# A change to a kernel

A Trainium2 kernel in raw Bass. Each change is traced through the code before it is run; then its result is given, and at the end why.

## The inputs

From the reference program:

~~~python
D_MODEL = 2048
BATCH = 1
SEQ = 256
DEPTH = 1
D_MIX = D_MODEL
SSD_WIDTH = D_MIX // 2
ATT_WIDTH = D_MIX - SSD_WIDTH
SSD_HEAD_DIM = 64
SSD_HEADS = SSD_WIDTH // SSD_HEAD_DIM
SSD_GROUPS = 2
SSD_STATE = 128
SSD_CHUNK = 128
CONV_WIDTH = 4
CONV_CH = SSD_WIDTH + 2 * SSD_GROUPS * SSD_STATE
ATT_HEAD_DIM = 64
ATT_HEADS = ATT_WIDTH // ATT_HEAD_DIM
ATT_KV_HEADS = 4
ATT_GROUP = ATT_HEADS // ATT_KV_HEADS
KV_WIDTH = ATT_KV_HEADS * ATT_HEAD_DIM
CMP_BLOCK = 32
CMP_STRIDE = 16
CMP_HIDDEN = 256
SEL_BLOCK = 64
N_SELECT = 16
WINDOW = 512
Q_BLOCK = 128
N_BRANCH = 3
ROPE_THETA = 500000.0
ROPE_DIM = ATT_HEAD_DIM // 4
D_FF = -((-8 * D_MODEL) // (3 * 256)) * 256
NORM_EPS = 1e-6
NEG_INF = -1e30
FORCE_SCORE = 1e4
IN_WIDTHS = (SSD_WIDTH, CONV_CH, SSD_HEADS, ATT_WIDTH, KV_WIDTH, KV_WIDTH, KV_WIDTH, KV_WIDTH, KV_WIDTH, KV_WIDTH, ATT_HEADS * N_BRANCH)
D_IN = sum(IN_WIDTHS)
A_HEAD_DIM = 128
A_WIDTH = D_MODEL // 2
A_HEADS = A_WIDTH // A_HEAD_DIM
A_CHUNK = 64
def setup_inputs(seed=0):
    out = dict(first_inputs(seed))
    for name, value in second_inputs(seed + 1).items():
        if name != "x":
            out[name + "_2"] = value
    return out
def setup_inputs(seed=0):
    import zlib
    import numpy as np
    out = dict(_drawn_inputs(seed))
    spreads = {}
    factors = {'conv_b': 3.892,
     'cmp_pe_k': 8.0,
     'b_fox_f_2': 6.386,
     'hgrn_norm_w_2': 6.011,
     'norm_mix_post_2': 3.464,
     'norm_ffn_pre_2': 3.327,
     'norm_ffn_post_2': 4.973}
    for name, (base, spread) in spreads.items():
        noise = np.random.default_rng([zlib.crc32(name.encode()), seed]).standard_normal(out[name].shape)
        drawn = base * np.exp(spread * noise) if base else spread * noise
        out[name] = jnp.asarray(drawn.astype(out[name].dtype))
    for name, factor in factors.items():
        out[name] = (out[name] * factor).astype(out[name].dtype)
    return out
~~~

## The kernel

This version passes the check below. Parts that the changes do not touch are left out, as marked.

~~~python
import numpy as np
import concourse.bass as bass
from concourse import mybir
from contextlib import ExitStack
P = 128
D = 2048
T = 256
KT = D // P
CH = 512
FF = 5632
NCH = FF // CH
GROUPS = [(0, 4), (4, 8), (8, 11)]
# ... lines 13 to 16 left out
LEVELS = [64, 32, 16, 8, 4, 2, 1]
# ... lines 18 to 29 left out
class Engine:
    def __init__(self, sem):
        self.sem, self.n, self.queue, self.seen = sem, 0, [], {}
    def do(self, fn, inc=True):
# ... lines 34 to 36 left out
    def wait(self, *marks):
        for m in marks:
            if m is not None and self.seen.get(m[0].name, 0) < m[1]:
                self.seen[m[0].name] = m[1]
                self.queue.append((m, None))
    def last(self):
        return (self.sem, self.n) if self.n else None
    def play(self, eng):
        for fn, inc in self.queue:
            if inc is None:
                eng.wait_ge(fn[0], fn[1])
            else:
                ins = fn(eng)
                if inc:
                    ins.then_inc(self.sem, 1)
def build(nc, ins, out, tap=None):
# ... lines 53 to 58 left out
    MUL, ADD, SUB, MAX, MIN = ALU.mult, ALU.add, ALU.subtract, ALU.max, ALU.min
    ctx = ExitStack()
    with ctx:
# ... lines 62 to 71 left out
        scr = sb("scr", [P, 2, D])
        cst = sb("cst", [P, NCST])
        sm = sb("sm", [P, 1280])
        RB = sb("RB", [P, T])
        WN = (nc.sbuf_bytes_remaining // 4 - 64) // 2 * 2
        with nc.sbuf_tensor("W", [P, WN], F) as Wt:
# ... lines 78 to 81 left out
        def C(name, rows=P):
            o, w = OFF[name]
            return cst[0:rows, o:o + w]
        V = Engine(sem("s_dve"))
        A = Engine(sem("s_act"))
        E = Engine(sem("s_pe"))
        S = Engine(sem("s_sp"))
# ... lines 89 to 91 left out
        s_bc = sem("s_bc")
        s_out = sem("s_out")
        s_k = sem("s_k")
        s_keep = sem("s_keep")
        def W_(o, *shape):
            n = int(np.prod(shape))
            ap = W[:, o:o + n]
            if len(shape) == 2:
                return ap.rearrange("p (a b) -> p a b", a=shape[0])
            if len(shape) == 3:
                return ap.rearrange("p (a b c) -> p a b c", a=shape[0], b=shape[1])
            if len(shape) == 4:
                return ap.rearrange("p (a b c d) -> p a b c d", a=shape[0], b=shape[1], c=shape[2])
            return ap
# ... lines 106 to 114 left out
        def bc(ap, axis, shape):
            return ap.unsqueeze(axis).to_broadcast(shape)
        def act(o, i, f=ACT.Copy, w=(), own=True, **kw):
            A.wait(*w)
            if own:
                A.wait(A.last())
            return A.do(lambda e: e.activation(o, i, f, **kw))
        def tt(o, a, b, op, w=(), own=True):
            V.wait(*w)
            if own:
                V.wait(V.last())
            return V.do(lambda e: e.tensor_tensor(o, a, b, op))
# ... lines 127 to 131 left out
        def stt(o, a, s, b, op0, op1, w=(), own=True):
            V.wait(*w, V.last() if own else None)
            return V.do(lambda e: e.scalar_tensor_tensor(out=o, in0=a, scalar=s, in1=b, op0=op0, op1=op1))
# ... lines 135 to 137 left out
        def vcopy(o, a, w=()):
            V.wait(*w, V.last())
            return V.do(lambda e: e.tensor_copy(o, a))
        def mm(o, l, r, start=True, stop=True, inc=False, w=(), skip=False):
            E.wait(*w)
            return E.do(lambda e: e.matmul(o, l, r, start=start, stop=stop, skip_group_check=skip), inc)
        def tp(o, i, inc=False, w=()):
            E.wait(*w)
            k = i.shape[0]
            return E.do(lambda e: e.transpose(o, i, C("ident")[0:k, 0:k]), inc)
        class Banks:
            def __init__(self):
                self.free, self.busy, self.at = [[] for _ in range(4)], [False] * 4, 0
            def get(self):
                for _ in range(4):
                    i = self.at
                    self.at = (self.at + 1) % 4
                    if not self.busy[i]:
                        break
                else:
                    raise AssertionError("no bank")
                self.busy[i] = True
                E.wait(*self.free[i])
                return i
            def ap(self, i):
                return ps[:, 4 + i, :]
            def put(self, i, *marks):
                self.busy[i] = False
                self.free[i] = list(marks)
        B = Banks()
        def fence():
            marks = [V.last(), A.last(), E.last()]
            for e in (V, A, E):
                e.wait(*marks)
        items = []
        def item(name, src, kind, ks, ncols, opnd="x", rawonly=False):
            items.append(dict(name=name, src=src, kind=kind, ks=ks, nc=ncols, op=opnd, raw=rawonly))
        def kpairs(a, b):
            return [[k, k + 1] for k in range(a, b, 2)]
        w_in1, w_n1, cmp1, w_outd, gu1, dn1 = (ins[n] for n in ("w_in1", "w_n1", "cmp1", "w_out1", "gu1", "dn1"))
        names = ["k", "q0", "q1", "v", "c", "x0", "x1", "x2", "z0", "z1"]
        kinds = dict(k="feat", q="feat", v="tok", c="feat", x="feat", z="tok")
        for n, nm in enumerate(names):
# ... lines 181 to 187 stand in the diff
            item(f"1oa{c}", w_outd[c][4:8], "tok", kpairs(0, 8), CH, "h")
        for c in range(4):
            item(f"1os{c}", w_outd[c][0:4], "tok", kpairs(8, 16), CH, "h")
        def ffn_items(b, gu, dn):
            for g, (c0, c1) in enumerate(GROUPS):
                for c in range(c0, c1):
# ... lines 194 to 201 left out
        for n, nm in enumerate(names):
# ... lines 203 to 213 left out
        for it in items:
# ... lines 215 to 218 left out
        def pump_dma(upto=10 ** 9):
            while state["dma"] < min(len(units), upto):
                j = state["dma"]
                if j >= NRAW:
# ... lines 223 to 225 left out
                    S.wait(*old["freed"])
                u = units[j]
                slot = j % NRAW
                S.queue.append((lambda e, u=u, slot=slot: e.dma_start(raw[:, slot, 0:u["n"]], u["src"]).then_inc(s_raw[slot], 16), False))
# ... lines 230 to 250 left out
        pair_free = [[], []]
        opnd_ready = {"x": [None] * KT, "h": [None] * KT}
        opnds = {"x": (xhi, xlo), "h": (hhi, hlo)}
        later = []
        def due(n):
            for t in [t for t in later if t[0] <= n]:
                later.remove(t)
# ... lines 258 to 264 stand in the diff
            hi_t, lo_t = opnds[it["op"]]
            nU = len(it["ks"])
            ncol = it["nc"]
            for ui in range(nU):
                gi = it["first"] + ui
# ... lines 270 to 272 left out
                if ui == 0:
                    E.wait(*pair_free[pair])
                if it["raw"]:
                    E.wait(u["landed"])
                    w4 = raw[:, gi % NRAW, 0:u["n"]].rearrange("p (k n) -> p k n", n=ncol)
                    kv = 0 if it["name"] == "1mk" else 1
                    for kk, k in enumerate(u["ks"]):
                        for ht in range(2):
                            last = mm(banks[0][:, ht * 60:ht * 60 + 60], w4[:, kk, ht * 128:ht * 128 + 128],
                                      flat[:, kv, k, :], start=(k == 0 and ht == 0), stop=(k == 15),
                                      inc=(kk == len(u["ks"]) - 1 and ht == 1), skip=True,
# ... lines 284 to 286 left out
                else:
                    E.wait(u["hi"])
# ... lines 289 to 292 left out
                    for kk, k in enumerate(u["ks"]):
                        E.wait(*(opnd_ready[it["op"]][k] or ()))
                        f0 = ui == 0 and kk == 0
                        l0 = ui == nU - 1 and kk == nk - 1
                        if it["kind"] == "tok":
                            for tb in range(2):
# ... lines 299 to 303 left out
                                last = mm(o, xh_, wl[:, kk, :], start=False, stop=l0, w=(u["lo"],),
                                          inc=(kk == nk - 1 and tb == 1))
                        else:
                            for ct in range(4):
                                o = banks[ct // 2][:, (ct % 2) * 256:(ct % 2) * 256 + 256]
                                wh_ = wh[:, kk, ct * 128:ct * 128 + 128]
                                wl_ = wl[:, kk, ct * 128:ct * 128 + 128]
                                mm(o, wh_, hi_t[:, k, :], start=(f0 and ct % 2 == 0), stop=False, skip=True)
                                mm(o, wh_, lo_t[:, k, :], start=False, stop=False, skip=True)
                                last = mm(o, wl_, hi_t[:, k, :], start=False, stop=l0, skip=True, w=(u["lo"],),
                                          inc=(kk == nk - 1 and ct == 3))
# ... lines 315 to 330 stand in the diff
        def flush():
# ... lines 332 to 337 stand in the diff
        junk = W_(WN - 512, 512)
        ones = C("OS")[:, 0:128]
        class Row:
            def __init__(self, width, chunks):
                self.width, self.parts, self.rs, self.m = width, small(2, chunks), small(2), None
            def add(self, tb, c, src, w):
                self.m = act(junk[:, 0:src.shape[1]], src, ACT.Square, accum_out=self.parts[:, tb, c:c + 1], w=w)
            def finish(self):
                p, r = self.parts, self.rs
                m = self.m
                if p.shape[2] > 1:
                    m = vdo(lambda e: e.reduce_sum(r, p, AX), w=(m,))
                else:
                    m = vcopy(r, p[:, :, 0], w=(m,))
                m = ts(r, r, 1.0 / self.width, EPS, MUL, ADD, w=(m,))
                m = act(r, r, ACT.Sqrt, w=(m,))
                self.m = vdo(lambda e: e.reciprocal(r, r), w=(m,))
                return self.m
        RB2 = RB[:, :].unsqueeze(1).to_broadcast([P, 2, T])
# ... lines 357 to 367 left out
        def evac_split(dst, k, pb, m, wcols, prior):
            hi_t, lo_t = opnds[dst]
            A.wait(*prior)
            V.wait(*prior)
# ... lines 372 to 382 left out
        def tiles_T(dst, k, col, marks, wcols=None, prior=(), src=scr):
            b = B.get()
            pb = B.ap(b)
            for j in range(2):
                for tb in range(2):
                    m = tp(pb[:, j * 256 + tb * 128:j * 256 + tb * 128 + 128], src[:, tb, col + j * 128:col + j * 128 + 128],
                           inc=(j == 1 and tb == 1), w=marks)
            ms = evac_split(dst, k, pb, m, wcols, prior)
            B.put(b, *ms)
            return m
        G = W_(8192, 2, CH)
        Hb = W_(8192 + 1024, 2, CH)
# ... lines 395 to 418 stand in the diff
                    for j in range(0, 4, 2):
                        fst["h_free"] = tiles_T("h", 4 * (c - g0) + j, j * 128, (ms[-1],), prior=(fst.get("down"),), src=Hb)
                later.append((pe_units[0] + 2, transposes))
                return ms
            def ev_down(it, banks, last):
                c = int(it["name"].split("_")[1])
                g = int(it["name"][3])
                fst["down"] = last
                ms = []
                for tb in range(2):
                    o = dst[:, tb, c * CH:c * CH + CH]
                    if g == 0 and not acc_first:
                        ms.append(act(o, banks[tb], w=(last,)))
                    else:
                        ms.append(tt(o, o, banks[tb], ADD, w=(last, A.last() if g == 1 and not acc_first else None)))
                if g == 2:
                    done(c, ms[-1])
# ... lines 436 to 442 stand in the diff
        qr = W_(2048, 8, T)
        kr = W_(4096, 4, T)
        vt = W_(5120, 2, CH)
        xT = W_(6144, 12, T)
        sz = W_(9216, 2, 1024)
        kraw = W_(11264, 4, T)
        ckv = W_(12288, 4, T)
        flat = W_(13312, 2, 16, 60)
        hid = W_(15232, 2, 2, 60)
        hrep = W_(15472, 2, 240)
        BD = W_(15952, 2, CH)
# ... lines 454 to 463 stand in the diff
        aa = small(2, 16)
        zsum = small(24, 4)
        mnx = small(24, 4)
        mx16 = small(16)
        wgt = small(16)
# ... lines 469 to 471 left out
        R1 = {}
        def ev_feat(dst, row, scale=None):
            def ev(it, banks, last):
                n = int(it["name"][-1]) if it["name"][-1].isdigit() else 0
                ms = []
                for b in range(2):
                    o = dst[:, n * 4 + 2 * b:n * 4 + 2 * b + 2, :]
                    pv = banks[b].rearrange("p (a b) -> p a b", a=2)
                    if scale is None:
                        ms.append(tt(o, pv, RB2, MUL, w=(last, R1["RB"])))
                    else:
                        ms.append(stt(o, pv, scale, RB2, MUL, MUL, w=(last, R1["RB"])))
                R1[it["name"]] = ms[-1]
                return ms
            return ev
# ... lines 487 to 504 left out
        def rope(src, dst, ntile, ready):
            pend = None
            for t in list(range(0, ntile, 2)) + [None]:
                if pend is not None:
                    b, m, p = pend
                    rv = RT[:, 0:512].rearrange("p (a b) -> p a b", a=2)
                    tt(dst[:, p:p + 2, :], src[:, p:p + 2, :], bc(C("cos"), 1, [P, 2, T]), MUL, w=ready)
                    m = tt(rv, B.ap(b).rearrange("p (a b) -> p a b", a=2), bc(C("sin"), 1, [P, 2, T]), MUL, w=(m,), own=False)
                    B.put(b, m)
                    R1["rope"] = tt(dst[:, p:p + 2, :], dst[:, p:p + 2, :], rv, ADD)
                if t is not None:
                    b = B.get()
                    m = mm(B.ap(b), C("perm"), src[:, t:t + 2, :].rearrange("p a b -> p (a b)"), inc=True, w=ready)
                    pend = (b, m, t)
                yield
        def attend(tasks):
# ... lines 521 to 523 left out
            for i in range(n + 4):
# ... lines 525 to 529 left out
                if 1 <= i < n + 1:
                    t = tasks[i - 1]
                    Kn, nh = t["Kn"], t["nh"]
                    mk = C("cm")[:, 256 - Kn:256]
# ... lines 534 to 537 left out
                        V.do(lambda e, r=r, pb=pb, mn=mn, mk=mk, Kn=Kn, sc=t["scale"], SXt=SXt: e.tensor_tensor_reduce(
                            out=SXt[:, r * Kn:r * Kn + Kn], in0=pb[:, r * Kn:r * Kn + Kn], in1=mk, scale=-sc, scalar=3e38,
                            op0=ADD, op1=MIN, accum_out=mn[:, r:r + 1]))
                    B.put(t["sb_"], V.last())
                    A.wait(V.last(), pm_free[i % 2])
                    for r in range(nh):
                        sx = act(PMs[i % 2][:, r * Kn:r * Kn + Kn], SXt[:, r * Kn:r * Kn + Kn], ACT.Exp, scale=-1.0,
                                 bias=mn[:, r:r + 1], accum_out=zs[:, r:r + 1], own=False)
# ... lines 546 to 550 left out
                if 3 <= i < n + 3:
# ... lines 552 to 555 left out
                    E.wait(t["pt"])
# ... lines 557 to 564 left out
                if i < n:
                    t = tasks[i]
                    t["sb_"] = B.get()
                    t["sm"] = t["scores"](B.ap(t["sb_"]))
                yield
# ... lines 570 to 577 stand in the diff
                Kn, p0 = 128 * (tb + 1), (g % 2) * 64
                nb = tb + 1
                def scores(pb):
                    for r in range(nh):
                        m = mm(pb[:, r * Kn:r * Kn + Kn], qr[p0:p0 + 64, (g // 2) * 4 + r0 + r, tb * 128:tb * 128 + 128],
                               kr[p0:p0 + 64, br * 2 + g // 2, 0:Kn], inc=(r == nh - 1))
# ... lines 584 to 619 left out
        def compressed():
# ... lines 621 to 644 left out
            for tb in range(2):
# ... lines 646 to 680 left out
                for gp in range(2):
                    b = B.get()
                    pb = B.ap(b)
                    mo = mm(pb, PTs[0][0:120, gp * 128:gp * 128 + 128], BD[0:120, gp, :], inc=True, w=(m, mbd))
                    rt = RT[:, 0:512].rearrange("p (h d) -> p h d", h=8)
                    m2 = tt(rt, pb.rearrange("p (h d) -> p h d", h=8), bc(t16a[:, 8 * gp:8 * gp + 8], 2, [P, 8, 64]), MUL, w=(mo, mw))
                    B.put(b, m2)
                    tt(att_o(tb, gp), att_o(tb, gp), rt, ADD, w=(m2,))
# ... lines 689 to 706 stand in the diff
            R1[it["name"]] = m
            return [m]
        def ev_v(it, banks, last):
            ms = [act(vt[:, tb, :], banks[tb], w=(last, rowA.m), scale=rowA.rs[:, tb:tb + 1]) for tb in range(2)]
            R1[it["name"]] = ms[-1]
            return ms
        def ev_g1(it, banks, last):
# ... lines 714 to 722 left out
            R1["1g"] = V.last()
            R1["1ga"] = A.last()
            return ms
        def ev_conv(it, banks, last):
            n = int(it["name"][-1])
# ... lines 728 to 749 stand in the diff
            ms = [act(sz[:, tb, n * 512:n * 512 + 512], banks[tb], ACT.Silu, w=(last, rowA.m), scale=rowA.rs[:, tb:tb + 1]) for tb in range(2)]
            R1[it["name"]] = ms[-1]
            return ms
        xs = W_(2048, 2, 1024)
        xd = W_(11264, 2, 1024)
        ys = W_(13312, 2, 1024)
# ... lines 756 to 765 stand in the diff
            for k in range(0, 8, 2):
# ... lines 767 to 774 stand in the diff
                    pb = B.ap(b)
                    for j in range(4):
                        m = tp(pb[:, j * 128:j * 128 + 128], xT[:, 4 * q + j, tb * 128:tb * 128 + 128], inc=(j == 3), w=(R1["1x2"],))
                    a = act(xs[:, tb, q * 512:q * 512 + 512], pb, w=(m,))
                    B.put(b, a)
# ... lines 780 to 784 left out
            mb = act(Bt, pb[:, 0:256], w=(m,))
            B.put(b, mb)
            for tb in range(2):
                mx = tt(xd[:, tb, :].rearrange("p (h d) -> p h d", h=16), xs[:, tb, :].rearrange("p (h d) -> p h d", h=16),
# ... lines 789 to 813 left out
            pb = B.ap(b)
            for c in range(2):
                for g in range(2):
                    m = mm(pb[:, (2 * c + g) * 128:(2 * c + g) * 128 + 128], xT[:, 8 + g, c * 128:c * 128 + 128],
                           xT[:, 10 + g, c * 128:c * 128 + 128], inc=(c == 1 and g == 1))
# ... lines 819 to 866 stand in the diff
        ak = W_(S0 + 4096, 8, T)
        ai = W_(S0 + 6144, 2, 1024)
        AM = W_(S0 + 8192, 8, 128)
        A2 = W_(S0 + 9216, 4, 128)
        DD = W_(S0 + 9728, 4, T)
        QE = W_(S0 + 10752, 4, T)
        KE = W_(S0 + 11776, 4, T)
# ... lines 874 to 876 left out
        def lower_bounds():
# ... lines 878 to 887 left out
            A.wait(m)
        def ev_af(it, banks, last):
# ... lines 890 to 896 left out
            mk = act(ab[:, t:t + 4, :], ab[:, t:t + 4, :], ACT.Sigmoid)
            for t in range(n * 4, n * 4 + 4):
                ts(ak[:, t, :], ak[:, t, :], lbt[:, 1, t:t + 1], None, MUL, w=(mk,))
                act(ab[:, t, :], ab[:, t, :], ACT.Ln, scale=lbt[:, 1, t:t + 1], bias=lbt[:, 0, t:t + 1], w=(mk,))
                V.wait(A.last())
# ... lines 902 to 924 left out
        def hgrn():
            E.wait(R1["2ai1"])
            for hg in range(2):
                h0 = 4 * hg
# ... lines 929 to 932 left out
                seq = [0, 128] + LEVELS
                mE = None
                def decay(m_):
                    nb = T // (2 * m_)
                    bv = ab[:, h0:h0 + 4, :].rearrange("p h (n s m) -> p (h n) s m", s=2, m=m_)
                    dv = DD.rearrange("p h (n s m) -> p (h n) s m", s=2, m=m_)
                    anc = bv[:, :, 0, m_ - 1].unsqueeze(2).to_broadcast([P, 4 * nb, m_])
# ... lines 940 to 955 stand in the diff
                        for r in range(4):
                            m = mm(pb[:, r * 128:r * 128 + 128], kl[:, r, 0:128], ql[:, r, 128:256], inc=(r == 3), w=(me,))
                    else:
                        bs = [B.get(), B.get()]
                        for c in range(2):
                            pb = B.ap(bs[c])
                            for r in range(4):
                                m = mm(pb[:, r * 128:r * 128 + 128], kl[:, r, c * 128:c * 128 + 128], ql[:, r, c * 128:c * 128 + 128],
                                       inc=(r == 3 and c == 1), w=(me,))
# ... lines 965 to 970 stand in the diff
                        lix = 0 if m_ == 0 else 1 + LEVELS.index(m_)
                        mask = C("lev")[:, lix * 128:lix * 128 + 128].bitcast(I32)
                        for c in range(2):
                            pb = B.ap(bs[c])
                            B.put(bs[c], vdo(lambda e, c=c, pb=pb, mask=mask: e.copy_predicated(
# ... lines 976 to 979 left out
                for c in range(2):
# ... lines 981 to 983 left out
                    for r in range(4):
                        hd = h0 + r
                        o = pb[:, r * 128:r * 128 + 128]
                        m = mm(o, AM[:, 4 * c + r, :], ai[:, c, hd * 128:hd * 128 + 128], start=True, stop=(c == 0), w=(ma,),
                               inc=(r == 3 and c == 0))
# ... lines 989 to 1023 left out
        def fox():
            nonlocal SXt, PMs, PTs
            SXt, PMs, PTs = foxw[0], foxw[1:3], foxw[3:5]
            E.wait(R1["2bv1"], R1["2bk1"])
            A.wait(R1["oa"])
            V.wait(A.last())
# ... lines 1030 to 1092 left out
        def ev_acc(dst, add, row=None):
            def ev(it, banks, last):
                n = int(it["name"][-1])
                ms = []
                for tb in range(2):
                    o = dst[:, tb, n * 512:n * 512 + 512]
                    ms.append(tt(o, o, banks[tb], ADD, w=(last,)) if add else act(o, banks[tb], w=(last,)))
                    if row is not None:
                        row.add(tb, n, o, (ms[-1],))
                R1["acc"] = ms[-1]
                if add:
                    V.wait(ms[-1])
                return ms
            return ev
# ... lines 1107 to 1114 left out
        def chunk_T(n, m, row, wname, src=h, delay=1, prior=None):
            def go():
                for tb in range(2):
                    row.add(tb, n, src[:, tb, n * 512:n * 512 + 512], (m,))
                for j in range(0, 4, 2):
                    tiles_T("x", 4 * n + j, n * 512 + j * 128, (m,), wcols=lambda k: C(wname)[:, k:k + 1] if isinstance(wname, str) else wname[:, k:k + 1],
                            prior=(prior or m,), src=src)
                if n == 3:
                    row.finish()
            if delay:
                later.append((pe_units[0] + delay, go))
            else:
                go()
        rowA, rowS, rowF, rowX, rowY, rowP, rowZ = Row(D, 4), Row(1024, 2), Row(D, 4), Row(D, 4), Row(D, 4), Row(D, 4), Row(D, 4)
        rowG = Row(D, 4)
# ... lines 1130 to 1133 left out
        def load(sem_, o, i):
            n_c[0] += 1
            S.queue.append((lambda e: e.dma_start(o, i).then_inc(sem_, 16), False))
# ... lines 1137 to 1145 left out
        for tb in range(2):
            load(s_x, h[:, tb, :], ins["x"][tb])
        load(s_k, cst[:, NPAR:], ins["cst"][:, NPAR:])
        A.wait((s_c, 16))
# ... lines 1150 to 1154 left out
                lo = stt(xlo[:, k, :], xt[:, k, :], w, xhi[:, k, :].bitcast(F), MUL, SUB, w=(hi, (s_xt[q], 16)))
                opnd_ready["x"][k] = (hi, lo)
        def start_side():
            yield
            x_tiles(1)
            yield
# ... lines 1161 to 1212 stand in the diff
                    o = h[:, tb, c * 512:c * 512 + 512]
                    m = stt(o, o, rowX.rs[:, tb:tb + 1], bcw[:, c * 512:c * 512 + 512], MUL, MUL, w=(rowX.m, E.last()))
                    rowZ.add(tb, c, o, (m,))
                    if c % 2:
# ... lines 1217 to 1229 stand in the diff
        run(["2ai0", "2ai1"], ev_t1024(ai))
        V.wait((s_keep, 16))
        side = hgrn()
        run(["2ag0", "2ag1"], ev_t1024(gsil, ACT.Silu), side)
        run(["2bq0", "2bq1"], ev_feat(bq, None, 128.0 ** -0.5), side)
# ... lines 1235 to 1237 left out
        side = chain(side, fox())
        run([f"2ga{c}" for c in range(4)], ev_ga(0), side)
        run([f"2gb{c}" for c in range(4)], ev_ga(1), side)
        for _ in side:
            pass
        xdone = E.last()
        m = V.last()
        for k in range(0, 8, 2):
            tiles_T("x", k, k * 128, (R1["oa"],), wcols=lambda kk: C("hnw"), prior=(xdone,))
        for k in range(8, 16, 2):
# ... lines 1248 to 1286 stand in the diff
        with nc.Block() as block:
            @block.sync
            def _(e):
                S.play(e)
            @block.scalar
            def _(e):
                A.play(e)
            @block.vector
            def _(e):
                V.play(e)
            @block.tensor
            def _(e):
                E.play(e)
def constants():
# ... lines 1301 to 1303 left out
    def put(name, a):
        o, w = OFF[name]
        c[:a.shape[0], o - NPAR:o - NPAR + w] = a.reshape(a.shape[0], -1)
# ... lines 1307 to 1328 left out
    ct, st = np.ones((128, T), f), np.zeros((128, T), f)
# ... lines 1330 to 1362 left out
    aq, af, ai, ag, bq, bk, bv, bf, ga, gb = np.split(w2, np.cumsum([1024] * 7 + [8, 2048]), axis=1)
    w2p = np.concatenate([af, aq, ai, ag, bq, bk, bv, ga, gb], axis=1)
    cw = a["conv_w"][0]
# ... lines 1366 to 1369 left out
        cols.append(np.concatenate([pe, pe], axis=0))
# ... lines 1371 to 1397 left out
    ins = {k[3:]: nc.dram_tensor(k, v.shape, mybir.dt.float32, kind="ExternalInput").ap() for k, v in arrays.items()}
# ... lines 1399 to 1402 left out
~~~

## The check

Each version is built for the chip and then run in the instruction-level simulator with its race detector on. The run must end, and the outputs must be finite and agree with the reference within bounds. A version can fail by a data race, a semaphore race, a deadlock, NaN or inf, wrong values, a read of memory that it has not written, or a refusal by the build. The simulator fills memory that was never written with NaN and refuses most reads of bytes that still belong to an earlier tile.

## Change 1, to the kernel above

~~~diff
--- before.py
+++ after.py
@@ -181,7 +181,7 @@
             item("1" + nm, w_in1[n], kinds[nm[0]], kpairs(0, KT), CH)
             if nm == "v":
                 item("1g", w_n1, "tok", [list(range(KT))], 64)
-            if nm == "c":
+            if nm == "x0":
                 item("1mk", cmp1[0], "cmp", [list(range(4 * u, 4 * u + 4)) for u in range(4)], 256, rawonly=True)
                 item("1mv", cmp1[1], "cmp", [list(range(4 * u, 4 * u + 4)) for u in range(4)], 256, rawonly=True)
         for c in range(4):
@@ -258,7 +258,8 @@
                 t[1]()
         pe_units = [0]
         pair_at = [0]
-        def run_item(it, evac):
+        held = []
+        def run_item(it, evac, defer=False):
             pair = pair_at[0] % 2
             pair_at[0] += 1
             banks = [ps[:, 2 * pair, :], ps[:, 2 * pair + 1, :]]
@@ -315,16 +316,21 @@
                     split_free[s] = last
                 pe_units[0] += 1
                 if ui == nU - 1:
-                    pair_free[pair] = list(evac(it, banks, last))
+                    if defer:
+                        def put_off(pair=pair, banks=banks, last=last):
+                            pair_free[pair] = list(evac(it, banks, last))
+                        held.append(put_off)
+                    else:
+                        pair_free[pair] = list(evac(it, banks, last))
                 due(pe_units[0])
                 yield
         item_at = [0]
-        def run(names, evac, side=None, ratio=1):
+        def run(names, evac, side=None, ratio=1, defer=False):
             for nm in names:
                 it = items[item_at[0]]
                 item_at[0] += 1
                 assert it["name"] == nm, (it["name"], nm)
-                for _ in run_item(it, evac):
+                for _ in run_item(it, evac, defer):
                     for _ in range(ratio):
                         if side is not None:
                             next(side, None)
@@ -332,6 +338,13 @@
             for t in list(later):
                 later.remove(t)
                 t[1]()
+        def both(*gens):
+            gens = list(gens)
+            while gens:
+                for g in list(gens):
+                    if next(g, gens) is gens:
+                        gens.remove(g)
+                yield
         def chain(*gens):
             for g in gens:
                 yield from g
@@ -395,24 +408,26 @@
         bcw = W_(WN - 512 - 2048, D)
         bc_n = [0]
         def load_bcw(i, marks):
-            S.wait(*marks)
+            def go():
+                S.wait(*marks)
+                S.queue.append((lambda e: e.dma_start(bcw, ins["wb"][i]).then_inc(s_bc, 16), False))
             bc_n[0] += 1
-            S.queue.append((lambda e: e.dma_start(bcw, ins["wb"][i]).then_inc(s_bc, 16), False))
+            later.append((pe_units[0] + 4, go))
             return (s_bc, 16 * bc_n[0])
         fst = {}
-        def ffn(b, acc_first, row, done):
+        def ffn(b, acc_first, row, done, side=None, before=()):
             dst = h if b == 1 else scr
             def ev_gate(it, banks, last):
                 ms = []
                 for tb in range(2):
-                    ms.append(act(G[:, tb, :], banks[tb], ACT.Silu, w=(last, fst.get("g_free"), row.m), scale=row.rs[:, tb:tb + 1]))
+                    ms.append(act(G[:, tb, :], banks[tb], ACT.Silu, w=(last, fst.get("g_free"), row.m) + tuple(before), scale=row.rs[:, tb:tb + 1]))
                 fst["g"] = ms[-1]
                 return ms
             def ev_up(it, banks, last):
                 c = int(it["name"][3:])
                 ms = []
                 for tb in range(2):
-                    ms.append(stt(Hb[:, tb, :], banks[tb], row.rs[:, tb:tb + 1], G[:, tb, :], MUL, MUL, w=(last, fst["g"], fst.get("h_free"))))
+                    ms.append(stt(Hb[:, tb, :], banks[tb], row.rs[:, tb:tb + 1], G[:, tb, :], MUL, MUL, w=(last, fst["g"], fst.get("h_free")) + tuple(before)))
                 fst["g_free"] = ms[-1]
                 g0 = [a for a, z in GROUPS if a <= c < z][0]
                 def transposes():
@@ -436,7 +451,7 @@
                 return ms
             for g, (c0, c1) in enumerate(GROUPS):
                 for c in range(c0, c1):
-                    run([f"{b}fg{c}"], ev_gate)
+                    run([f"{b}fg{c}"], ev_gate, side)
                     run([f"{b}fu{c}"], ev_up)
                 run([f"{b}fd{g}_{c}" for c in range(4)], ev_down)
         qf = W_(0, 8, T)
@@ -454,10 +469,10 @@
         SX = W_(16976, 512)
         PMs = [W_(17488, 512), W_(18000, 512)]
         PTs = [W_(18512, 512), W_(19024, 512)]
-        CT = W_(19536, 2, T)
-        RT = W_(20048, 1024)
-        kcT = W_(21072, 60)
-        assert 21132 <= WN - 512, WN
+        RT = W_(20048, 512)
+        CT = W_(20560, 4, T)
+        kcT = W_(21584, 60)
+        assert 21644 <= WN - 512, WN
         flat_ready = []
         gs = small(2, 48)
         dt = small(2, 16)
@@ -570,8 +585,6 @@
         def att_o(tb, hh):
             return scr[:, tb, 1024 + hh * 512:1024 + hh * 512 + 512].rearrange("p (h d) -> p h d", h=8)
         def attention1():
-            yield from rope(kraw, kr, 4, (R1["1k"],))
-            yield from rope(qf, qr, 8, (R1["1q1"],))
             E.wait(R1["rope"], R1["1v"])
             tasks = []
             def task(tb, hh, br, g, r0, nh, first, lastt):
@@ -689,18 +702,21 @@
                 yield
         def flatten():
             pes = [C("pek"), C("pev")]
-            m0 = R1["1c"]
             for kv in range(2):
-                for hh in range(4):
-                    p0 = (hh % 2) * 64
-                    src = ckv[p0:p0 + 64, kv * 2 + hh // 2, :].rearrange("p (i j) -> p i j", j=16)
+                for par in range(2):
+                    p0 = par * 64
                     for jp in range(2):
                         for q in range(2):
-                            o = flat[jp * 64:jp * 64 + 64, kv, 8 * q:8 * q + 8, hh * 15:hh * 15 + 15]
-                            i_ = src[:, q:q + 15, jp:16:2].rearrange("p i j -> p j i")
-                            pe = pes[kv][p0:p0 + 64, 16 * q + jp:16 * q + 16:2].unsqueeze(2).to_broadcast([64, 8, 15])
-                            tt(o, i_, pe, ADD, w=(m0,))
-            flat_ready.append(V.last())
+                            for hq in range(2):
+                                src = ckv[p0:p0 + 64, kv * 2 + hq, :].rearrange("p (i j) -> p i j", j=16)
+                                c0 = (2 * hq + par) * 15
+                                o = flat[jp * 64:jp * 64 + 64, kv, 8 * q:8 * q + 8, c0:c0 + 15]
+                                i_ = src[:, q:q + 15, jp:16:2].rearrange("p i j -> p j i")
+                                pe = pes[kv][p0:p0 + 64, 16 * q + jp:16 * q + 16:2].unsqueeze(2).to_broadcast([64, 8, 15])
+                                m = tt(o, i_, pe, ADD, w=(R1["1c"],), own=False)
+                    if kv == 1 and par == 1:
+                        flat_ready.append(m)
+                    yield
         def ev_cmp(it, banks, last):
             kv = 0 if it["name"] == "1mk" else 1
             m = act(hid[:, kv, :, :], banks[0][:, 0:120].rearrange("p (a b) -> p a b", a=2), ACT.Silu, w=(last,))
@@ -728,22 +744,23 @@
             ms = []
             cw = C("convw")
             for b in range(2):
-                m = tt(CT, banks[b].rearrange("p (a b) -> p a b", a=2), RB2, MUL, w=(last, R1["RB"], A.last()))
-                ms.append(m)
-                for c2 in range(2):
-                    t = n * 4 + 2 * b + c2
-                    act(xT[:, t, :], CT[:, c2, :], ACT.Identity, scale=cw[:, t * 4 + 3:t * 4 + 4], bias=C("convb")[:, t:t + 1], w=(m,))
-                for s in range(1, 4):
-                    for c2 in range(2):
-                        t = n * 4 + 2 * b + c2
-                        o = xT[:, t, :]
-                        stt(o[:, s:T], CT[:, c2, 0:T - s], cw[:, t * 4 + 3 - s:t * 4 + 4 - s], o[:, s:T], MUL, ADD, w=(A.last(),))
-            V.wait(V.last())
-            A.wait(V.last())
-            for ct in range(0, 4, 2):
-                t = n * 4 + ct
-                act(xT[:, t:t + 2, :], xT[:, t:t + 2, :], ACT.Silu)
-            R1[it["name"]] = A.last()
+                ms.append(tt(CT[:, 2 * b:2 * b + 2, :], banks[b].rearrange("p (a b) -> p a b", a=2), RB2, MUL,
+                             w=(last, R1["RB"], R1.get("tap0"))))
+            first = [None] * 4
+            def taps(j):
+                if j < 4:
+                    t = n * 4 + j
+                    first[j] = R1["tap0"] = act(xT[:, t, :], CT[:, j, :], ACT.Identity, scale=cw[:, t * 4 + 3:t * 4 + 4],
+                                                bias=C("convb")[:, t:t + 1], w=(ms[1],), own=False)
+                if j > 0:
+                    t = n * 4 + j - 1
+                    o = xT[:, t, :]
+                    for q in range(1, 4):
+                        m = stt(o[:, q:T], CT[:, j - 1, 0:T - q], cw[:, t * 4 + 3 - q:t * 4 + 4 - q], o[:, q:T], MUL, ADD, w=(first[j - 1],))
+                    if j == 4:
+                        R1["taps", n] = m
+            for j in range(5):
+                later.append((pe_units[0] + 1 + j, lambda j=j: taps(j)))
             return ms
         def ev_z(it, banks, last):
             n = int(it["name"][-1])
@@ -756,10 +773,10 @@
         xe = W_(15360, 1024)
         st = W_(16384, 2, 512)
         cbm = W_(17408, 4, 128)
-        UA = W_(17920, 4, 128)
-        EE = W_(18432, 4, 128)
-        MM = W_(18944, 4, 128)
-        Bt = W_(19456, 256)
+        UA = W_(17920, 2, 4, 128)
+        EE = W_(18944, 2, 4, 128)
+        MM = W_(19968, 2, 4, 128)
+        Bt = W_(20992, 256)
         def attention_T():
             yield
             marks = (V.last(),)
@@ -767,8 +784,14 @@
                 tiles_T("h", k, 1024 + k * 128, marks, prior=marks + (E.last(), A.last()))
                 yield
         def ssd():
+            while ("taps", 2) not in R1:
+                yield
             V.wait(E.last(), A.last())
             A.wait(E.last(), V.last())
+            for t in range(0, 12, 4):
+                m = act(xT[:, t:t + 4, :], xT[:, t:t + 4, :], ACT.Silu, w=(R1["taps", 2],), own=False)
+            R1["1x2"] = m
+            yield
             for tb in range(2):
                 for q in range(2):
                     b = B.get()
@@ -819,48 +842,55 @@
             mcb = tt(cbm, pb.rearrange("p (a b) -> p a b", a=4), bc(C("U"), 1, [P, 4, 128]), MUL, w=(m,))
             B.put(b, mcb)
             yield
-            seg_free = m_free = None
-            for c in range(2):
-                for g in range(2):
-                    ob = B.get()
-                    po = B.ap(ob)
-                    for hq in range(2):
-                        h0 = 8 * g + 4 * hq
-                        mu = tt(UA, bc(C("U"), 1, [P, 4, 128]), bc(aa[:, c, h0:h0 + 4], 2, [P, 4, 128]), MUL, w=(seg_free,))
-                        b = B.get()
-                        pb = B.ap(b)
-                        seg_free = mm(pb, C("OS")[:, 128:256], UA.rearrange("p a b -> p (a b)"), inc=True, w=(mu,))
-                        me = act(EE, pb.rearrange("p (a b) -> p a b", a=4), ACT.Exp, w=(seg_free, V.last()))
-                        B.put(b, me)
-                        mk = tt(MM, EE, bc(cbm[:, 2 * c + g, :], 1, [P, 4, 128]), MUL, w=(me, m_free, mcb))
-                        yield
-                        for r in range(4):
-                            hd = h0 + r
-                            m_free = mm(po[:, (4 * hq + r) * 64:(4 * hq + r) * 64 + 64], MM[:, r, :], xd[:, c, hd * 64:hd * 64 + 64],
-                                        inc=(r == 3), w=(mk, mx))
-                        yield
+            dsk = bc(C("dsk"), 2, [P, 16, 64])
+            m = tt(xs[:, 1, :].rearrange("p (h d) -> p h d", h=16), xs[:, 1, :].rearrange("p (h d) -> p h d", h=16), dsk, MUL, w=(mx,))
+            tt(ys[:, 1, :], ys[:, 1, :], xs[:, 1, :], ADD, w=(m,))
+            my = tt(ys[:, 0, :].rearrange("p (h d) -> p h d", h=16), xs[:, 0, :].rearrange("p (h d) -> p h d", h=16), dsk, MUL)
+            yield
+            part = [(g, c, hq) for g in range(2) for c in range(2) for hq in range(2)]
+            n = len(part)
+            mu, seg, me, mk, va, obs = {}, {}, {}, {}, {}, {}
+            for i in range(-1, n + 4):
+                if 0 <= i < n:
+                    b = B.get()
+                    seg[i] = mm(B.ap(b), C("OS")[:, 128:256], UA[:, i % 2, :, :].rearrange("p a b -> p (a b)"), inc=True, w=(mu[i],))
+                    me[i] = act(EE[:, i % 2, :, :], B.ap(b).rearrange("p (a b) -> p a b", a=4), ACT.Exp, w=(seg[i], mk.get(i - 2)), own=False)
+                    B.put(b, me[i])
+                if i >= 3 and i - 3 < n and part[i - 3][2] == 1:
+                    g, c, _ = part[i - 3]
                     yv = ys[:, c, g * 512:g * 512 + 512]
-                    if c == 0:
-                        m = vcopy(yv, po, w=(m_free,))
-                    else:
-                        m = tt(yv, yv, po, ADD, w=(m_free, V.last()))
+                    ob = obs.pop((g, c))
+                    m = tt(yv, yv, B.ap(ob), ADD, w=(va[i - 3], my))
                     B.put(ob, m)
-            for tb in range(2):
-                m = tt(xs[:, tb, :].rearrange("p (h d) -> p h d", h=16), xs[:, tb, :].rearrange("p (h d) -> p h d", h=16),
-                       bc(C("dsk"), 2, [P, 16, 64]), MUL, w=(mx,))
-                m = tt(ys[:, tb, :], ys[:, tb, :], xs[:, tb, :], ADD, w=(m,))
-                R1[f"y{tb}"] = m
-            yield
-        def ssd_finish():
-            for tb in range(2):
-                m = tt(scr[:, tb, 0:1024], ys[:, tb, :], sz[:, tb, :], MUL, w=(R1[f"y{tb}"], R1["1z1"]))
-                for c in range(2):
-                    rowS.add(tb, c, scr[:, tb, c * 512:c * 512 + 512], (m,))
-            yield
-            for k in range(0, 8, 2):
-                tiles_T("h", 8 + k, k * 128, (m,), wcols=lambda kk: C("snw")[:, kk - 8:kk - 7], prior=(m,))
-            rowS.finish()
-            yield
+                    o = scr[:, c, g * 512:g * 512 + 512]
+                    m = tt(o, yv, sz[:, c, g * 512:g * 512 + 512], MUL, w=(m, R1[f"1z{g}"]))
+                    rowS.add(c, g, o, (m,))
+                    if c == 1:
+                        R1["yg", g] = m
+                        if g == 1:
+                            rowS.finish()
+                if 0 <= i - 1 < n:
+                    g, c, _ = part[i - 1]
+                    mk[i - 1] = tt(MM[:, (i - 1) % 2, :, :], EE[:, (i - 1) % 2, :, :], bc(cbm[:, 2 * c + g, :], 1, [P, 4, 128]), MUL,
+                                   w=(me[i - 1], va.get(i - 3), mcb))
+                if i + 1 < n:
+                    g, c, hq = part[i + 1]
+                    h0 = 8 * g + 4 * hq
+                    mu[i + 1] = tt(UA[:, (i + 1) % 2, :, :], bc(C("U"), 1, [P, 4, 128]), bc(aa[:, c, h0:h0 + 4], 2, [P, 4, 128]), MUL,
+                                   w=(seg.get(i - 1),))
+                if 0 <= i - 2 < n:
+                    g, c, hq = part[i - 2]
+                    if hq == 0:
+                        obs[g, c] = B.get()
+                    for r in range(4):
+                        hd = 8 * g + 4 * hq + r
+                        va[i - 2] = mm(B.ap(obs[g, c])[:, (4 * hq + r) * 64:(4 * hq + r) * 64 + 64], MM[:, i % 2, r, :],
+                                       xd[:, c, hd * 64:hd * 64 + 64], inc=(r == 3), w=(mk[i - 2], mx))
+                if i in (7, 11):
+                    g = i == 11
+                    for k in range(4 * g, 4 * g + 4, 2):
+                        tiles_T("h", 8 + k, k * 128, (R1["yg", g],), wcols=lambda kk: C("snw")[:, kk - 8:kk - 7], prior=(R1["yg", g],))
+                yield
         S0 = 8192
         aq = W_(S0, 8, T)
         ab = W_(S0 + 2048, 8, T)
@@ -940,16 +970,14 @@
                     tt(dv[:, :, 1, :], bv[:, :, 1, :], anc, SUB, w=(R1["2af1"], R1["2aq1"]))
                     md = tt(dv[:, :, 0, :], anc, bv[:, :, 0, :], SUB, own=False)
                     return act(DD, DD, ACT.Exp, w=(md,))
-                pend = None
+                def factors(m_):
+                    def v(ap):
+                        return ap.rearrange("p h (n s m) -> p (h n) s m", s=2, m=m_)
+                    tt(v(QE)[:, :, 1, :], v(aq[:, h0:h0 + 4, :])[:, :, 1, :], v(DD)[:, :, 1, :], MUL, w=(mE, E.last()))
+                    return tt(v(KE)[:, :, 0, :], v(ak[:, h0:h0 + 4, :])[:, :, 0, :], v(DD)[:, :, 0, :], MUL, own=False)
+                me = R1["2aq1"]
                 for li, m_ in enumerate(seq):
-                    if m_:
-                        def v(ap):
-                            return ap.rearrange("p h (n s m) -> p (h n) s m", s=2, m=m_)
-                        tt(v(QE)[:, :, 1, :], v(aq[:, h0:h0 + 4, :])[:, :, 1, :], v(DD)[:, :, 1, :], MUL, w=(mE, E.last()))
-                        me = tt(v(KE)[:, :, 0, :], v(ak[:, h0:h0 + 4, :])[:, :, 0, :], v(DD)[:, :, 0, :], MUL, own=False)
-                        ql, kl = QE, KE
-                    else:
-                        ql, kl, me = aq[:, h0:h0 + 4, :], ak[:, h0:h0 + 4, :], R1["2aq1"]
+                    ql, kl = (QE, KE) if m_ else (aq[:, h0:h0 + 4, :], ak[:, h0:h0 + 4, :])
                     if m_ == 128:
                         bs = [B.get()]
                         pb = B.ap(bs[0])
@@ -965,6 +993,8 @@
                     if li + 1 < len(seq):
                         mE = decay(seq[li + 1])
                     yield
+                    if li + 1 < len(seq):
+                        me = factors(seq[li + 1])
                     if m_ == 128:
                         B.put(bs[0], vcopy(A2, B.ap(bs[0]).rearrange("p (a b) -> p a b", a=4), w=(m,)))
                     else:
@@ -1161,52 +1191,58 @@
             x_tiles(2)
             yield
             x_tiles(3)
-            yield
+            for _ in range(6):
+                yield
             for tb in range(2):
                 for c in range(4):
                     rowA.add(tb, c, h[:, tb, c * 512:c * 512 + 512], ((s_x, 32),))
-            yield
+                yield
             rowA.finish()
             E.wait((s_k, 16))
             V.wait((s_k, 16))
             A.wait((s_k, 16))
             R1["RB"] = spread(rowA.rs, (rowA.m,))
+            held.pop()()
+            yield
         x_tiles(0)
         side = start_side()
         next(side)
-        run(["1k"], ev_feat(kraw, None), side)
-        run(["1q0", "1q1"], ev_feat(qf, None))
-        run(["1v"], ev_v)
+        run(["1k"], ev_feat(kraw, None), side, defer=True)
+        run(["1q0"], ev_feat(qf, None), side)
+        for _ in side:
+            pass
+        assert not held
+        run(["1q1"], ev_feat(qf, None), rope(kraw, kr, 4, (R1["1k"],)))
+        run(["1v"], ev_v, rope(qf, qr, 8, (R1["1q1"],)))
         run(["1g"], ev_g1)
         att = attention1()
         run(["1c"], ev_feat(ckv, None), att)
-        flatten()
+        side = both(att, flatten())
+        run(["1x0"], ev_conv, side)
         run(["1mk", "1mv"], ev_cmp, att)
         def second():
             yield from att
             yield from compressed()
             yield from attention_T()
             yield from ssd()
-            yield from ssd_finish()
         side = second()
-        run(["1x0", "1x1", "1x2"], ev_conv, side)
+        run(["1x1", "1x2"], ev_conv, side)
         run(["1z0", "1z1"], ev_z, side)
         while opnd_ready["h"][7] is None:
             next(side)
         run([f"1oa{c}" for c in range(4)], ev_acc(h, True), side)
         for _ in side:
             pass
+        before = (V.last(), A.last(), E.last())
         run([f"1os{c}" for c in range(4)], ev_os)
-        flush()
-        fence()
-        mb = load_bcw(0, [V.last(), A.last(), E.last()])
+        mb = load_bcw(0, before)
         def done1(c, m):
             chunk_T(c, m, rowX, fwn)
         A.wait(tt(fwn, C("fnl"), C("nmp"), MUL))
-        ffn(1, True, rowF, done1)
-        flush()
+        ffn(1, True, rowF, done1, before=before)
         lower_bounds()
         def x2():
+            yield
             V.wait(mb)
             for tb in range(2):
                 for c in range(4):
@@ -1217,13 +1253,18 @@
                         yield
             m = rowZ.finish()
             R1["rsB"] = tt(rsB, rowZ.rs, rowX.rs, MUL)
+            while not held:
+                yield
             R1["RB"] = spread(rsB, (R1["rsB"],))
+            held.pop()()
+            yield
             S.wait(m)
             S.queue.append((lambda e: e.dma_start(keep, h[:, :, :].rearrange("p a b -> p (a b)")).then_inc(s_keep, 16), False))
         keep = nc.dram_tensor("keep", (P, 2 * D), F, kind="Internal").ap()
         ones256 = C("OS")[:, 0:1].to_broadcast([P, T])
         side = x2()
-        run(["2af0", "2af1"], ev_af, side)
+        run(["2af0"], ev_af, side, defer=True)
+        run(["2af1"], ev_af, side)
         for _ in side:
             pass
         run(["2aq0", "2aq1"], ev_feat(aq, None))
@@ -1248,39 +1289,45 @@
             R1["o_T"] = tiles_T("x", k, k * 128, (R1["fox"],), prior=(xdone,))
         S.wait(R1["o_T"])
         S.queue.append((lambda e: e.dma_start(h[:, :, :].rearrange("p a b -> p (a b)"), keep).then_inc(s_keep, 16), False))
+        mb = load_bcw(1, [V.last(), A.last(), E.last()])
         run([f"2ua{c}" for c in range(4)], ev_ua)
         run([f"2ub{c}" for c in range(4)], ev_ub)
+        before = (V.last(), A.last(), E.last())
+        def ev_o(it, banks, last):
+            c = int(it["name"][-1])
+            ms = []
+            for tb in range(2):
+                rowY.add(tb, c, banks[tb], (last,))
+                ms.append(tt(scr[:, tb, c * 512:c * 512 + 512], banks[tb], bcw[:, c * 512:c * 512 + 512], MUL, w=(rowY.m, mb)))
+            return ms
+        run([f"2o{c}" for c in range(4)], ev_o)
+        mb2 = load_bcw(2, [V.last()])
+        V.wait((s_keep, 32))
+        rowY.finish()
+        def post(c, row, tb):
+            y, o = scr[:, tb, c * 512:c * 512 + 512], h[:, tb, c * 512:c * 512 + 512]
+            return stt(o, y, row.rs[:, tb:tb + 1], o, MUL, ADD, w=(row.m,), own=False)
+        prior = E.last()
+        def posts():
+            for c in range(4):
+                post(c, rowY, 0)
+                chunk_T(c, post(c, rowY, 1), rowP, "nfp", delay=0, prior=prior)
+                yield
+                if c:
+                    yield
+        def done2(c, m):
+            for tb in range(2):
+                y = scr[:, tb, c * 512:c * 512 + 512]
+                rowG.add(tb, c, y, (m,))
+                m = tt(y, y, bcw[:, c * 512:c * 512 + 512], MUL, w=(rowG.m, mb2))
+        side = posts()
+        next(side)
+        ffn(2, False, rowP, done2, side=side, before=before)
         flush()
-        fence()
-        mb = load_bcw(1, [V.last(), A.last(), E.last()])
-        run([f"2o{c}" for c in range(4)], ev_acc(scr, False, rowY))
-        V.wait((s_keep, 32), mb)
-        m = rowY.finish()
-        def post(c, row):
-            for tb in range(2):
-                y, o = scr[:, tb, c * 512:c * 512 + 512], h[:, tb, c * 512:c * 512 + 512]
-                stt(y, y, row.rs[:, tb:tb + 1], bcw[:, c * 512:c * 512 + 512], MUL, MUL, w=(row.m,), own=False)
-            for tb in range(2):
-                y, o = scr[:, tb, c * 512:c * 512 + 512], h[:, tb, c * 512:c * 512 + 512]
-                m = tt(o, o, y, ADD)
-            return m
-        prior = E.last()
+        rowG.finish()
         for c in range(4):
-            m = post(c, rowY)
-            chunk_T(c, m, rowP, "nfp", delay=0, prior=prior)
-        fence()
-        mb = load_bcw(2, [V.last()])
-        def done2(c, m):
-            for tb in range(2):
-                rowG.add(tb, c, scr[:, tb, c * 512:c * 512 + 512], (m,))
-        ffn(2, False, rowP, done2)
-        flush()
-        m = rowG.finish()
-        V.wait(mb)
-        for c in range(4):
-            m = post(c, rowG)
-            S.wait(m)
-            for tb in range(2):
+            for tb in range(2):
+                S.wait(post(c, rowG, tb))
                 S.queue.append((lambda e, tb=tb, c=c: e.dma_start(out[tb][:, c * 512:c * 512 + 512], h[:, tb, c * 512:c * 512 + 512]).then_inc(s_out, 16), False))
         S.wait((s_out, 16 * 8))
         assert item_at[0] == len(items) and state["dma"] == len(units)
~~~

### Trace

1. Hunks, in order.
   - Items "1mk"/"1mv" move behind "1x0".
   - `run_item` gains `defer`/`held`; `both` is new.
   - `load_bcw` queues its DMA through `later`, four units on.
   - `ffn` takes `side` and `before`.
   - `RT` shrinks to 512, `CT` grows to [4,T] at 20560, and `kcT` moves to 21584.
   - The rope calls leave `attention1`; `flatten` becomes a generator.
   - `ev_conv` spreads its taps over units.
   - `UA`, `EE`, `MM` are doubled and `ssd` is pipelined with `ssd_finish` folded in.
   - `hgrn` computes factors a level ahead.
   - The driver drops several `flush`/`fence` calls; `ev_o` and `posts` are new, and `done2` is rewritten.

2. Item order. The list gives 1c, 1x0, 1mk, 1mv, 1x1, and the runs ask for the same order. Bank pairs come from the running `pair_at`, so parity follows.

3. Deferred 1k: is the pair released and RB known in time? One `next(side)` comes first. The 8 units of 1k take the side through x_tiles(1..3) and the six empty yields. Units 1 and 2 of 1q0 trace the two `rowA.add` pairs; unit 3 traces finish, spread and `held.pop()()`. The evac of 1q0 is at unit 8, after `R1["RB"]`. 1q1 is the next user of pair 0, and `pair_free[0]` is set by then.

4. Deferred 2af0: does `x2` read `rowX.m` too early, now that the flush is gone? Chunk 3 is due one unit after the last down item. `due` runs before the yield of unit 1, and `x2` starts with a bare `yield`, so `rowX.finish` is traced first. Operands k=12..15 are needed only at unit 7. `held` fills at unit 8, and the following `next` spreads and pops. The in-place `stt` on h waits `rowX.m` and `E.last()`, which cover the A and PE readers.

5. Ropes. `rope(kraw...)` needs 3 steps and `rope(qf...)` 5, each inside 8 units. Both argument marks exist when the calls are made, and `R1["rope"]` is the last one. The `own=False` write to RT follows a `tt` that waited `V.last()`, so the earlier add has finished with RT. Printed uses of RT stay within 0:512.

6. Flatten. hh = 2*hq+par gives c0 = hh*15 and source tile kv*2+hh//2, the same elements as before. Outputs are disjoint and inputs wait `R1["1c"]`. Four yields fit into 1x0, so `flat_ready` is filled before 1mk.

7. Convolution. Evac n writes all of CT after waiting for `R1["tap0"]`. Taps fall due at +1..+5 units and the next conv evac comes at least 8 later. So all A reads are covered by tap0 and the V reads by own. Tap j-1 on V waits `first[j-1]`. CT 20560..21584 overlaps MM 19968..20992 and Bt. Can ssd write there early? It idles until `("taps", 2)` exists, then makes V and A wait for each other and E, so no.

8. Silu on xT. Each of three calls waits `R1["taps",2]`; that V mark follows every Identity through its own waits. `R1["1x2"]` is the last Silu, which the transposes wait on.

9. ssd pipeline, n=8.
   - i=-1: mu0 into UA[0].
   - i=0: seg0, me0 into EE[0]; mu1.
   - i=1: mk0 into MM[0]; mu2 into UA[0] waits seg0.
   - i=2: me2 into EE[0] waits mk0; va0 reads MM[0].
   - i=3: mk2 into MM[0] waits va0; va1 reads MM[1].
   - i=4: part 1 has hq=1, and V reads the bank after va1 and frees it; va2 then opens (0,1).
   - i=10: part 7 finishes and rowS.finish is called; i=11, the last trip, transposes group 1.
   
   At i=7 `("yg", False)` equals `("yg", 0)`, set at i=6. Each 64-column output is a single start/stop matmul, so clearing written-bits in its bank costs nothing.

10. Does ssd reach `R1["1z0"]` or `R1["1z1"]` before they exist? It leaves its idle loop no sooner than unit 5 of z0. Printed yields put i=4 near unit 13 and i=8 near unit 17 at the earliest; the evacs are at 8 and 16. Hidden yields only add steps. This margin is thin but holds.

11. ssd values. ys[1] gets D*x, ys[0] starts as D*x, and each then gains its po, the same sum as before. The hidden lines that first fill ys[1] are left out; V's own wait covers a V writer.

12. hgrn. `factors(next)` runs after the current level's matmuls are traced and waits `mE, E.last()`, so QE/KE are free. The next `decay` overwrites DD after those V reads in order through own. The variable `m` for the bank evacuation is not rebound.

13. Removed fence after 1os. G and Hb writes wait `before`, taken after ssd. Operand h is rewritten after transposes that follow 1os on PE; the Trainium skill's TensorE page says matmuls complete in program order. The V write to h in ev_down follows rowF's A reads through `fst["g"]`. bcw starts no lower than 19596, above Hb's end at 10240, and its DMA waits `before`.

14. Removed flush before 2o. Where `later` holds ev_ub transposes with a delay of a unit or two, `due` traces them before unit 7 asks for k=12. ev_ub is left out.

15. ev_o. A squares `banks[tb]`, then V reads the same bank after `rowY.m`. Could A and V collide there? At tb=1 A is on the other bank, so the collision that the Trainium skill's PSUM page describes does not arise. The V mark covers A for the pair release. bcw(1) is queued four units into 2ua, ahead of its wait; bcw(2) waits the last ev_o product, the last reader.

16. posts. Chunk 0 before fg0, chunk 1 after unit 1, chunk 2 after unit 3, chunk 3 after unit 5. k=4 is needed at unit 3, k=8 at unit 5, k=12 at unit 7. `rowP.m` exists at the evac. A's g=0 write of scr follows the rowP adds, which waited the final post mark. done2 squares y before multiplying; `rowG.finish` follows the products, and each output DMA waits its own post.

17. Semaphores. s_bc reaches 16, 32 and 48 with each stage waited by V before the next DMA is queued behind a V mark, so two are never in flight.

18. Forecast. No printed line leads to a failure. The riskiest new access is MM/Bt over CT, closed by `while ("taps", 2) not in R1` and the two waits after it. What remains is hidden code around ev_ub, ev_os and the ys[1] writer.

Verdict before the run: it passes the check (chance of passing: 79 in 100).

### Result

The version passed the check.

## Why change 1 passed

A near version failed with a data race:

~~~text
RaceCondition: Single-core race (core 0)
READ(W) without proper synchronization with prior op WRITE(W) which is Activation instruction #217, but this READ is only synchronized with Activation instructions through #216.
Prior Instruction I-3189 : ACT Activation out=[dt.float32@W_set+8704:[[22576, 128], [1, 256]]] in=[dt.float32@W_set+21072:[[22576, 128], [1, 256]], dt.float32@cst_set+98:[[3169, 128], [1, 1]], dt.float32@cst_set+83:[[3169, 128], [1, 1]], 0] func=ActivationFunctionType.Identity  update:S[s_act]++1
[cut]
~~~

From that version to this one:

~~~diff
--- before.py
+++ after.py
@@ -758,5 +758,6 @@
                     for q in range(1, 4):
                         m = stt(o[:, q:T], CT[:, j - 1, 0:T - q], cw[:, t * 4 + 3 - q:t * 4 + 4 - q], o[:, q:T], MUL, ADD, w=(first[j - 1],))
-                    R1["taps", n] = m
+                    if j == 4:
+                        R1["taps", n] = m
             for j in range(5):
                 later.append((pe_units[0] + 1 + j, lambda j=j: taps(j)))
@@ -784,4 +785,6 @@
                 yield
         def ssd():
+            while ("taps", 2) not in R1:
+                yield
             V.wait(E.last(), A.last())
             A.wait(E.last(), V.last())
@@ -840,8 +843,8 @@
             B.put(b, mcb)
             yield
-            for tb in range(2):
-                m = tt(xs[:, tb, :].rearrange("p (h d) -> p h d", h=16), xs[:, tb, :].rearrange("p (h d) -> p h d", h=16),
-                       bc(C("dsk"), 2, [P, 16, 64]), MUL, w=(mx,))
-            my = tt(ys[:, 1, :], ys[:, 1, :], xs[:, 1, :], ADD, w=(m,))
+            dsk = bc(C("dsk"), 2, [P, 16, 64])
+            m = tt(xs[:, 1, :].rearrange("p (h d) -> p h d", h=16), xs[:, 1, :].rearrange("p (h d) -> p h d", h=16), dsk, MUL, w=(mx,))
+            tt(ys[:, 1, :], ys[:, 1, :], xs[:, 1, :], ADD, w=(m,))
+            my = tt(ys[:, 0, :].rearrange("p (h d) -> p h d", h=16), xs[:, 0, :].rearrange("p (h d) -> p h d", h=16), dsk, MUL)
             yield
             part = [(g, c, hq) for g in range(2) for c in range(2) for hq in range(2)]
@@ -858,5 +861,5 @@
                     yv = ys[:, c, g * 512:g * 512 + 512]
                     ob = obs.pop((g, c))
-                    m = tt(yv, (ys if c else xs)[:, c, g * 512:g * 512 + 512], B.ap(ob), ADD, w=(va[i - 3], my))
+                    m = tt(yv, yv, B.ap(ob), ADD, w=(va[i - 3], my))
                     B.put(ob, m)
                     o = scr[:, c, g * 512:g * 512 + 512]
~~~

The easiest place to break was the hand-over from `taps` to the Silu pass over `xT`. Here `if j == 4:` publishes `R1["taps", n]` only after the last tile's taps, and `while ("taps", 2) not in R1` holds `ssd` until then. That final V operation waits on `first[3]`, the last Identity of item 2, so every later reader behind this mark sees all Identity writes.

The near version set the mark at every j > 0 and had no loop. Its unsynchronized write is at 8704: (8704-6144)/256 = tile 10. Its input at 21072 is CT index 2, so it is the Identity of j=2, Activation #217. In that same `taps(2)` call the V work handles tile 9 and waits on `first[1]`, an earlier Activation, so a mark taken there need not cover #217. That agrees with the message, which puts the covered range at #216.

The reader is not named. Likely it is the Silu over tiles 8 to 11, with `w=(R1["taps",2],)` and `own=False`, on the same engine. The deciding rule, from the message, is that a read needs a synchronization covering its writer. The Trainium skill's VectorE page also reports a stale same-engine read on ScalarE, for an accumulator output used as the next scale. No chip run is shown.

The trace in hindsight. The forecast was right. Steps 7 and 8 decided it: the loop on `("taps", 2)`, and a V mark that "follows every Identity". Neither step quoted `if j == 4:`, the line that makes the mark mean this.

Step 3 is false where it says "the two `rowA.add` pairs": each of the two groups holds four adds, for c in 0 to 3. The unit count is unaffected.

Recounted, steps 9, 10 and 16 hold: i=4 at unit 13 and i=8 at unit 17 at the earliest, posts at units 1, 3 and 5. Steps 11 and 14 rested on left-out lines, for the `ys[1]` writer and ev_ub; step 10 used a minimum of printed yields. The pass settles these doubts, and the one about ev_os, for the simulator only.

To carry over. When work is split into deferred pieces and a later stage keys on a published mark, check that the mark is set only by the last piece, that it covers every writer of the range read, and that the reader's generator cannot reach the read before it is set.
